# A change to a kernel

A Trainium2 kernel in raw Bass. Each change is traced through the code before it is run; then its result is given, and at the end why.

## The inputs

From the reference program:

~~~python
D_MODEL = 1024
BATCH = 1
SEQ = 512
DEPTH = 2
N_META = 16
CHUNK = 128
EPS = 1e-6
SSD_HEADS = 16
SSD_HEAD_DIM = 64
SSD_INNER = SSD_HEADS * SSD_HEAD_DIM
SSD_GROUPS = 4
SSD_STATE = 128
SSD_CONV = 4
SSD_XBC = SSD_INNER + 2 * SSD_GROUPS * SSD_STATE
RET_HEADS = 4
RET_QK_DIM = 256
RET_V_DIM = 256
RET_QK_WIDTH = RET_HEADS * RET_QK_DIM
RET_WIDTH = RET_HEADS * RET_V_DIM
SB_HEADS = 16
SB_HEAD_DIM = 64
SB_WIDTH = SB_HEADS * SB_HEAD_DIM
LRU_WIDTH = 1024
LRU_BLOCKS = 8
LRU_BLOCK = LRU_WIDTH // LRU_BLOCKS
LRU_CONV = 4
LRU_C = 8.0
FFN_DIM = 2816
FFN_CONV = 3
MIX0_IN = SSD_INNER + SSD_XBC + SSD_HEADS + 2 * RET_QK_WIDTH + 2 * RET_WIDTH
MIX0_OUT = SSD_INNER + RET_WIDTH
MIX1_IN = 3 * SB_WIDTH + 2 * LRU_WIDTH
MIX1_OUT = SB_WIDTH + LRU_WIDTH
kernel_name = 'hybrid_ssd_retention_stickbreak_rglru_block'
~~~

The reference program's inputs, by name, type and shape:

~~~text
x: float32 [1, 512, 1024]
meta_tokens: float32 [16, 1024]
l0_mix_norm: float32 [1024]
l0_w_in: float32 [1024, 7184]
l0_ssd_conv_w: float32 [4, 2048]
l0_ssd_conv_b: float32 [2048]
l0_ssd_dt_bias: float32 [16]
l0_ssd_a_log: float32 [16]
l0_ssd_d: float32 [16]
l0_ssd_norm: float32 [1024]
l0_ret_norm: float32 [1024]
l0_w_out: float32 [2048, 1024]
l0_ffn_norm: float32 [1024]
l0_ffn_w_in: float32 [1024, 5632]
l0_ffn_conv_w: float32 [3, 5632]
l0_ffn_conv_b: float32 [5632]
l0_ffn_w_out: float32 [2816, 1024]
l1_mix_norm: float32 [1024]
l1_w_in: float32 [1024, 5120]
l1_lru_conv_w: float32 [4, 1024]
l1_lru_conv_b: float32 [1024]
l1_lru_wa: float32 [8, 128, 128]
l1_lru_ba: float32 [1024]
l1_lru_wx: float32 [8, 128, 128]
l1_lru_bx: float32 [1024]
l1_lru_lambda: float32 [1024]
l1_w_out: float32 [2048, 1024]
l1_ffn_norm: float32 [1024]
l1_ffn_w_in: float32 [1024, 5632]
l1_ffn_conv_w: float32 [3, 5632]
l1_ffn_conv_b: float32 [5632]
l1_ffn_w_out: float32 [2816, 1024]
final_norm: float32 [1024]
~~~

## The kernel

This version passes the check below. Parts that the changes do not touch are left out, as marked.

~~~python
import concourse.bass as bass
from concourse import mybir
from contextlib import ExitStack
P = 128
D_MODEL, SEQ, N_META = 1024, 512, 16
T = SEQ + N_META
H2 = T // 2
KD = D_MODEL // P
EPS = 1e-6
SSD_HEADS, SSD_GROUPS, HEAD = 16, 4, 64
HPG = SSD_HEADS // SSD_GROUPS
RET_HEADS = 4
# ... lines 13 to 71 left out
def build(nc, x_h, vec_h, cst_h, dec_h, w_dt, w_ssd, w_ret, w_out0, w_fi0, w_fo0, w_l1, w_out1, w_fi1, w_fo1,
# ... lines 73 to 76 left out
    with ctx:
# ... lines 78 to 100 left out
        with scope() as mix:
# ... lines 102 to 137 left out
            with scope() as s3:
# ... lines 139 to 154 left out
                lt, lb = (sb(n, [P, T], f32, s3) for n in ("lt", "lb"))
# ... lines 156 to 170 left out
        sp_ = ctx.enter_context(nc.psum_tensor("small", [P, 4, 512], f32))
# ... lines 172 to 204 left out
        xc_done, gates_done, tri_done, la_done, lb_done, root1_done = (
            sem(n) for n in ("xc_done", "gates_done", "tri_done", "la_done", "lb_done", "root1_done"))
        z_done, l_done, spf_done, suf_done, w_done, pv_done, so_done = (
            sem(n) for n in ("z_done", "l_done", "spf_done", "suf_done", "w_done", "pv_done", "so_done"))
        tvs_done, svtok_done, tso_done, ysb_done, gu_done, gth_done, ylru_done = (
            sem(n) for n in ("tvs_done", "svtok_done", "tso_done", "ysb_done", "gu_done", "gth_done", "ylru_done"))
# ... lines 211 to 215 left out
        def _(sp):
            def unit(w, src, kt=KD):
                wait_count(sp, lo_done, w.v - 1)
                sp.dma_start(raw[w.par][:, 0:kt * P], src).then_inc(raw_in[w.par], 16)
            for c in range(KD // 2):
                sp.dma_start(hT[:, 2 * c:2 * c + 2, :], x_h[:, 2 * c:2 * c + 2, :]).then_inc(h_in[c], 16)
                if c == 0:
                    unit(At(0, 0, 0), w_dt[0])
            unit(At(0, 0, 1), w_ssd[0])
            for c in range(1, 6):
                unit(At(6, 0, W_SSD + c), w_ssd[c])
            with sp.Fori(1, SSD_GROUPS) as g:
                for c in range(6):
                    unit(At(6, g, W_SSD + c), w_ssd[6 * g + c])
            for c in range(8):
                unit(At(8, 0, W_RET + c), w_ret[c])
            with sp.Fori(1, RET_HEADS) as r:
                for c in range(8):
                    unit(At(8, r, W_RET + c), w_ret[8 * r + c])
            def stream(base, n, src, kt=KD):
                with sp.Fori(0, n // 2) as i:
                    for s in range(2):
                        unit(At(2, i, base + s), src[2 * i + s], kt)
# ... lines 239 to 241 left out
            def l1_pair(i):
                for b in range(2):
                    for c in range(5):
# ... lines 245 to 250 left out
                        unit(At(10, i, W_L1 + 5 * b + c), w_l1[10 * i + 5 * b + c])
# ... lines 252 to 262 left out
        def _(pe):
# ... lines 264 to 393 left out
                def tile(i, s, first_pair):
                    for kh in range(per):
                        gemm(At(2 * per, i, wb + per * s + kh), At(2, i, tb + s), rhs_hi, rhs_lo, k0=kh * kt, kt=kt,
                             first=kh == 0, last=kh == per - 1, ready=ready if first_pair and s == 0 else None)
                for s in range(2):
                    tile(0, s, True)
                with pe.Fori(1, KD // 2) as i:
                    for s in range(2):
                        tile(i, s, False)
            def ffn_in(wb, tb, n):
                for s in range(2):
                    hgemm(At(2, 0, wb + s), At(2, 0, tb + s), ready=(nlo_done, KD * n) if s == 0 else None,
                          after=norm_behind(n) if s == 0 else None)
                with pe.Fori(1, KF) as i:
                    for s in range(2):
                        hgemm(At(2, i, wb + s), At(2, i, tb + s))
            project(W_OUT0 + KD, T_OUT0 + KD, y_hi, y_lo, KD, (ylo_done, KD), per=1)
            ffn_in(W_FI0, T_FI0, 1)
            project(W_FO0, T_FO0, hid_hi, hid_lo, KH, (hlo_done, 0))
            def scores(n, b, e):
                rows = slice(HEAD * e, HEAD * (e + 1))
                causal([ks[b][rows, :]], [qs[b][rows, :]], None, once=True)
                for j, _, _, bk, c0, _ in (PIECES[0], *PIECES[2:]):
                    ins = pe.matmul(sp_[0:SZ[j], bk, c0:c0 + SZ[j]], ident_b[0:SZ[j], 0:SZ[j]],
                                    never[0:SZ[j], 0:SZ[j]], start=False, stop=True, skip_group_check=True)
                ins.then_inc(z_done, 1)
            def suffix(n, e):
                head = 2 * n + e
                if e == 0:
                    pe.wait_ge(svtok_done, n + 1)
                for k, (bk, c0, w, at) in enumerate(OWN_BANKS):
                    pe.wait_ge(sphi_done, 3 * head + k + 1)
                    pe.matmul(sp_[:, bk, c0:c0 + w], neg_r[:, 0, :], sp_hi[:, at:at + w], start=False, stop=True,
                              skip_group_check=True)
                pe.wait_ge(spf_done, head + 1)
                for bk, c0, w, at in OWN_BANKS:
                    pe.matmul(sp_[:, bk, c0:c0 + w], neg_r[:, 0, :], sp_lo[:, at:at + w], start=False, stop=True,
                              skip_group_check=True)
                pe.wait_ge(lathi_done, 3 * head + 3)
                for bk, c0, w, _, part in LATER_BANKS:
                    pe.matmul(sp_[:, bk, c0:c0 + w], neg_r[:, 1, :], later_hi[part][:, 0:w], start=False, stop=True,
                              skip_group_check=True)
                pe.wait_ge(latlo_done, 3 * head + 3)
                for bk, c0, w, _, part in LATER_BANKS:
                    ins = pe.matmul(sp_[:, bk, c0:c0 + w], neg_r[:, 1, :], later_lo[part][:, 0:w], start=False,
                                    stop=True, skip_group_check=True)
                ins.then_inc(suf_done, 1)
            def values(n, e):
                pe.wait_ge(w_done, 2 * n + e + 1)
                wait_count(pe, so_done, 2 * n + e)
                mix_values(wts[e], lambda j: sv_tok[0:SZ[j], j, HEAD * e:HEAD * (e + 1)],
                           lambda i: sp_[0:SZ[i], 3, HEAD * i:HEAD * (i + 1)], pv_done)
            def heads_out(n):
                pe.wait_ge(so_done, 2 * n + 2)
                for i in range(NT):
                    dst = sp_[:, 3, P * i:P * (i + 1)] if i < 4 else sp_[:, 1, 32:32 + SZ[4]]
                    ins = pe.transpose(dst, so_tok[0:SZ[i], i, :], ident[0:SZ[i], 0:SZ[i]])
                ins.then_inc(tso_done, 1)
            def gates(n, b, half_n):
                pe.wait_ge(xc_done, n + 1)
                pe.wait_ge(gw_in[b], 16 * (half_n + 1))
                for gate, (b0, b1, c1) in enumerate(((0, 1, 0), (2, 1, 16))):
                    pe.matmul(sp_[:, b0, 0:512], gw[b][:, gate * P:(gate + 1) * P], xc[:, 0:512],
                              start=True, stop=True)
                    ins = pe.matmul(sp_[:, b1, c1:c1 + 16], gw[b][:, gate * P:(gate + 1) * P], xc[:, 512:T],
                                    start=True, stop=True)
                ins.then_inc(gates_done, 1)
            def v_out(n):
                wait_count(pe, ysb_done, n)
                for i in range(4):
                    pe.transpose(sp_[:, 3, P * i:P * (i + 1)], vs[:, P * i:P * (i + 1)], ident)
                for e, (bk, c0) in enumerate(V_LAST):
                    ins = pe.matmul(sp_[0:SZ[4], bk, c0:c0 + HEAD], vs[:, 512:T], ident[:, HEAD * e:HEAD * (e + 1)],
                                    start=True, stop=True)
                ins.then_inc(tvs_done, 1)
            def l1_small(i, b, unit, k):
                n = 2 * i + b
                before = not (isinstance(n, int) and n == 0)
                if (unit, k) == (0, 3) and before:
                    values(n - 1, 1)
                if (unit, k) == (0, 7):
                    if before:
                        heads_out(n - 1)
                    gates(n, b, i)
                if (unit, k) == (1, 3):
# ... lines 479 to 487 stand in the diff
                if (unit, k) == (4, 7):
                    suffix(n, 1)
            def l1_block(i, b, ready=None):
                for c in range(5):
                    def after(k):
                        l1_small(i, b, c, k)
                    hgemm(At(10, i, W_L1 + 5 * (b + 1) + c), At(10, i, T_L1 + 5 * (b + 1) + c),
                          ready=ready if c == 0 else None, after=after)
            for c in range(5):
                hgemm(At(10, 0, W_L1 + c), At(10, 0, T_L1 + c), ready=(nlo_done, 2 * KD) if c == 0 else None,
                      after=norm_behind(2) if c == 0 else None)
            for b in range(2):
                l1_block(0, b)
            with pe.Fori(1, 3) as i:
                for b in range(2):
                    l1_block(i, b)
            l1_block(3, 0)
            l1_block(3, 1, ready=(ylo_done, 2 * KD))
            for c in range(5, 8):
                def after(k):
                    if c == 5 and k == 3:
                        values(7, 1)
                    if c == 5 and k == 7:
                        heads_out(7)
                hgemm(At(0, 0, W_OUT1 + c), At(0, 0, T_OUT1 + c), after=after)
            project(W_OUT1 + KD, T_OUT1 + KD, y_hi, y_lo, KD, (ylo_done, 3 * KD), per=1)
            ffn_in(W_FI1, T_FI1, 3)
            project(W_FO1, T_FO1, hid_hi, hid_lo, KH, (hlo_done, KF))
            sum_squares(4)
        @block.scalar
        def _(act):
            ch = Chain(act, a_seq)
            def split_hi(w, kt=KD):
                act.wait_ge(raw_in[w.par], 16 * (w.half + 1))
                wait_count(act, unit_done, w.v - 1)
                act.activation(whi[w.par][:, 0:kt * P], raw[w.par][:, 0:kt * P], ACT.Copy).then_inc(hi_done, 1)
                act.wait_ge(hi_done, w.v + 1)
            def gained(n, m):
                act.activation(hn_hi[:, m, :], hT[:, m, :], ACT.Copy, scale=pcol(NORMS[n], m)).then_inc(nhi_done, 1)
            def square(n, m, s):
                wait_count(act, acc_done, KD * n + m - 1)
                act.activation(sq[:, s, :], hT[:, m, :], ACT.Square).then_inc(sq_done, 1)
            def root(n):
                act.wait_ge(ssq_done, n + 1)
                act.activation(halves(rstd[:]), sp_[:, 0:2, 0:H2], ACT.Sqrt, scale=1.0 / D_MODEL,
                               bias=eps_col[:, 0:1]).then_inc(root_done, 1)
            act.dma_start(vec[:], vec_h).then_inc(vec_in, 16)
            act.dma_start(cst[:], cst_h[:, 0:5 * P]).then_inc(const_in, 16)
            act.wait_ge(vec_in, 16)
            for m in range(KD):
                if m % 2 == 0:
                    act.wait_ge(h_in[m // 2], 16)
                gained(0, m)
                if m == 0:
                    split_hi(At(0, 0, 0))
                square(0, m, m % 2)
            split_hi(At(0, 0, 1))
            split_hi(At(6, 0, W_SSD + 1))
            act.wait_ge(prep_done, 1)
            root(0)
            act.activation(aexp[:], pcol("ssd_alog", rows=16), ACT.Exp).then_inc(aexp_done, 1)
            split_hi(At(6, 0, W_SSD + 2))
            act.wait_ge(dtx_done, 1)
            ch.link(act.activation(dtl, dtx, ACT.Abs))
            ch.link(act.activation(dtl, dtl, ACT.Exp, scale=-1.0))
            act.activation(dtl, dtl, ACT.Ln, bias=1.0).then_inc(dtl_done, 1)
            def load_bc(g):
                src = cs_d[bass.ds(HPG * g, HPG), :].unsqueeze(0).to_broadcast([P, HPG, T])
                act.dma_start(cs_bc[:], src).then_inc(bc_in, 16)
            def ssd_silu(g):
                act.wait_ge(conv_done, 4 * (g + 1))
                act.activation(xcv[:], xcv[:], ACT.Silu)
                act.wait_ge(pair_free[(T_SSD + 4) % 2], (T_SSD + 4) // 2 + 1 + 3 * g)
                act.activation(zc[:, 0, :], zc[:, 0, :], ACT.Silu)
            def ssd_small(g, step):
                if step == 0:
                    act.wait_ge(pair_free[(T_SSD + 5) % 2], (T_SSD + 5) // 2 + 1 + 3 * g)
                    act.activation(zc[:, 1, :], zc[:, 1, :], ACT.Silu).then_inc(silu_done, 1)
                if step == 1:
                    act.wait_ge(txs_done, g + 1)
# ... lines 568 to 592 left out
                if step == 6:
                    act.wait_ge(tout_done, g + 1)
                    for c in range(2):
                        act.activation(yT[:, 2 * g + c, 0:512], sp_[:, 2 * c, :], ACT.Copy, scale=pcol("ssd_norm", 2 * g + c))
                        ins = act.activation(yT[:, 2 * g + c, 512:T], sp_[:, 2 * c + 1, 0:16], ACT.Copy,
                                             scale=pcol("ssd_norm", 2 * g + c))
# ... lines 599 to 646 left out
                    ssd_small({0: SSD_GROUPS - 2, 6: SSD_GROUPS - 1}[c], 6)
                if c == 6:
                    act.wait_ge(yout_done, SSD_GROUPS)
                    act.dma_start(rope[:], cst_h[:, 5 * P:5 * P + 2 * T].rearrange("p (a t) -> p a t", a=2))\
                       .then_inc(tab_in, 16)
                    act.dma_start(rdec[:], dec_h).then_inc(tab_in, 16)
            ret_gate(0, 0)
            def ret_stage(r):
                for c in range(8):
                    split_hi(At(8, r, W_RET + c + 1))
                    if c == 0:
                        ret_gate(r - 1, 1)
                    if c == 7:
                        ret_gate(r, 0)
                    ret_small(r - 1, c)
            ret_stage(1)
            with act.Fori(2, RET_HEADS) as r:
                ret_stage(r)
            def y_part(dst, tiles, wb):
                for k, y in enumerate(tiles):
                    act.activation(dst[:, k, :], yT[:, y, :], ACT.Copy).then_inc(yhi_done, 1)
                    if k == 3:
                        split_hi(At(0, 0, wb + 1))
            act.wait_ge(unit_done, W_OUT0)
            y_part(hn_hi, EARLY[0], W_OUT0)
            ret_gate(RET_HEADS - 1, 1)
            ret_small(RET_HEADS - 1, 1)
            for c in range(1, 8):
                split_hi(At(0, 0, W_OUT0 + c + 1))
            def project(wb, tb, kt, n, per=2, following=True):
                def tile(i, s, m, last=False):
                    if per == 1 and not last:
                        split_hi(At(2, i, wb + s + 2))
                    if per == 2 and (following or not last):
                        split_hi(At(4, i, wb + 2 * s + 2), KD if last else kt)
                    if per == 2 and not last:
                        split_hi(At(4, i, wb + 2 * s + 3), kt)
                    t = At(2, i, tb + s)
                    act.wait_ge(pair_free[t.par], t.half + 1)
                    square(n, m, s)
                    if following:
                        gained(n, m)
                for s in range(2):
                    tile(0, s, s)
                with act.Fori(1, KD // 2 - 1) as i:
                    for s in range(2):
                        tile(i, s, 2 * i + s)
                tile(KD // 2 - 1, 0, KD - 2)
                tile(KD // 2 - 1, 1, KD - 1, last=True)
            def ffn_in(wb, tb, L):
                def gate(i):
                    act.wait_ge(cg_done, KF * L + i)
                    act.activation(cg[:], cg[:], ACT.Silu).then_inc(sg_done, 1)
                def hid(i):
                    act.wait_ge(hidf_done, KF * L + i)
                    act.activation(hid_hi[:, i - 1, :], hidf[:], ACT.Copy).then_inc(hhi_done, 1)
                split_hi(At(2, 0, wb + 2))
                def pair(i, kt=KD):
                    split_hi(At(2, i, wb + 1))
                    gate(i)
                    split_hi(At(2, i, wb + 2), kt)
                    hid(i)
                pair(1)
                with act.Fori(2, KF - 1) as i:
                    pair(i)
                pair(KF - 1, KH)
                split_hi(At(2, KF, wb + 1), KH)
                gate(KF)
                hid(KF)
            act.wait_ge(yret_done, RET_HEADS)
            y_part(y_hi, LATE[0], W_OUT0 + KD)
            project(W_OUT0 + KD, T_OUT0 + KD, KD, 1, per=1)
            split_hi(At(2, 0, W_FI0 + 1))
            root(1)
            ffn_in(W_FI0, T_FI0, 0)
            project(W_FO0, T_FO0, KH, 2)
            split_hi(At(10, 0, W_L1 + 1))
            root(2)
            act.wait_ge(spl_done, 1)
            ch.link(act.activation(nspt[:], pcol("lru_lam", 0, 8), ACT.Abs))
# ... lines 727 to 733 stand in the diff
                    ins = act.activation(lbuf[:, at:at + w], sp_[:, b, 0:w], ACT.Abs)
# ... lines 735 to 744 stand in the diff
                        act.activation(sp_hi[0:SZ[4], FULL:CAUSAL], spb[0:SZ[4], FULL:CAUSAL], ACT.Copy)
                    act.activation(sp_hi[:, at:at + w], spb[:, at:at + w], ACT.Copy).then_inc(sphi_done, 1)
                act.wait_ge(later_done, 2 * n + e + 1)
                for _, _, w, at, part in LATER_BANKS:
                    act.activation(later_hi[part][:, 0:w], later[:, at:at + w], ACT.Copy).then_inc(lathi_done, 1)
            def load_exp():
                act.activation(idle_a[:, 0:1], eps_col[:], ACT.Exp)
            def weigh(n, e):
                act.wait_ge(suf_done, 2 * n + e + 1)
                wait_count(act, pv_done, 2 * n + e - 1)
                for b, w, at in BANKS:
                    act.activation(wts[e][:, at:at + w], sp_[:, b, 0:w], ACT.Exp)
                act.activation(wts[e][0:SZ[4], FULL:CAUSAL], sp_[0:SZ[4], 2, 416:432], ACT.Exp).then_inc(w_done, 1)
            def l1_gates(n):
                act.wait_ge(gates_done, n + 1)
                wait_count(act, ylru_done, n)
                for dst, gate, (b0, b1, c1) in ((tr, 0, (0, 1, 0)), (ti, 1, (2, 1, 16))):
                    act.activation(dst[:, 0:512], sp_[:, b0, 0:512], ACT.Tanh, scale=0.5, bias=hb_col(gate, n))
                    ins = act.activation(dst[:, 512:T], sp_[:, b1, c1:c1 + 16], ACT.Tanh, scale=0.5,
                                         bias=hb_col(gate, n))
                ins.then_inc(tri_done, 1)
                act.wait_ge(tri_done, n + 1)
                act.activation(lt[:], tr, ACT.Tanh, scale=nsp_col(n), bias=nsp_col(n))
                act.activation(la, tr, ACT.Exp, scale=nsp_col(n), bias=nsp_col(n)).then_inc(la_done, 1)
                act.wait_ge(gu_done, n + 1)
                act.activation(ge, ge, ACT.Tanh, scale=GELU_C).then_inc(gth_done, 1)
            def l1_v(n):
# ... lines 772 to 778 stand in the diff
                ins.then_inc(svtok_done, 1)
            def l1_heads_out(n, following=True):
                act.wait_ge(tso_done, n + 1)
                act.activation(yT[:, n, 0:512], sp_[:, 3, :], ACT.Copy)
                if following:
                    act.wait_ge(gates_done, n + 2)
                act.activation(yT[:, n, 512:T], sp_[:, 1, 32:48], ACT.Copy).then_inc(ysb_done, 1)
            def hb_col(gate, n):
                return hb[:, gate, bass.ds(n, 1)]
            def nsp_col(n):
# ... lines 789 to 794 stand in the diff
                    split_hi(At(10, i, W_L1 + 5 * (b + 1) + c))
                before = not (isinstance(n, int) and n == 0)
                if before:
                    weigh(n - 1, 1)
                if early:
                    act.wait_ge(unit_done, W_OUT1)
                    y_part(hn_hi, EARLY[1], W_OUT1)
# ... lines 802 to 818 stand in the diff
            with act.Fori(1, 3) as i:
                ch.enter(i, 1, 8)
                for b in range(2):
                    l1_block(i, b)
            ch.leave(1, 3)
            l1_block(3, 0)
# ... lines 825 to 830 stand in the diff
            act.wait_ge(ysb_done, 8)
            act.wait_ge(ylru_done, 8)
            y_part(y_hi, LATE[1], W_OUT1 + KD)
            project(W_OUT1 + KD, T_OUT1 + KD, KD, 3, per=1)
            split_hi(At(2, 0, W_FI1 + 1))
            root(3)
            ffn_in(W_FI1, T_FI1, 1)
            project(W_FO1, T_FO1, KH, 4, following=False)
            root(4)
        @block.vector
        def _(ve):
            ch = Chain(ve, v_seq)
            def split_lo(w, kt=KD):
                ve.wait_ge(hi_done, w.v + 1)
                n = slice(0, kt * P)
                ve.tensor_tensor(wlo[w.par][:, n], raw[w.par][:, n], whi[w.par][:, n].bitcast(f32),
                                 ALU.subtract).then_inc(lo_done, 1)
                ve.wait_ge(lo_done, w.v + 1)
            def gained(n, m):
                ve.wait_ge(nhi_done, KD * n + m + 1)
                ve.scalar_tensor_tensor(hn_lo[:, m, :], hT[:, m, :], pcol(NORMS[n], m), hn_hi[:, m, :].bitcast(f32),
                                        ALU.mult, ALU.subtract).then_inc(nlo_done, 1)
            def add_squares(n, m, s, first=False):
                ve.wait_ge(sq_done, KD * n + m + 1)
                if first:
                    wait_count(ve, ssq_done, n)
                    ve.tensor_copy(acc[:], sq[:, s, :]).then_inc(acc_done, 1)
                else:
                    ve.wait_ge(acc_done, KD * n + m)
                    ve.tensor_tensor(acc[:], acc[:], sq[:, s, :], ALU.add).then_inc(acc_done, 1)
            def invert(n):
                ve.wait_ge(root_done, n + 1)
                ve.reciprocal(rstd[:], rstd[:]).then_inc(rstd_done, 1)
                ve.wait_ge(rstd_done, n + 1)
            def evacuate(w, t, dst, scale=None):
                ve.wait_ge(unit_done, w.v + 1)
                if scale is None:
                    ins = ve.tensor_tensor(dst, gout(t.par), halves(rstd[:]), ALU.mult)
                else:
                    ins = ve.scalar_tensor_tensor(dst, gout(t.par), scale, halves(rstd[:]), ALU.mult, ALU.mult)
                ins.then_inc(pair_free[t.par], 1)
            def conv(dst, src, taps, w0, b0, link, done):
                link(ve.tensor_scalar(dst, src[:, taps - 1:taps - 1 + T], w0(taps - 1), b0, ALU.mult, ALU.add))
                for k in range(taps - 2, -1, -1):
                    ins = ve.scalar_tensor_tensor(dst, src[:, k:k + T], w0(k), dst, ALU.mult, ALU.add)
                    if k:
                        link(ins)
                ins.then_inc(done, 1)
            for s in range(2):
                ve.memset(ub[:, s, 0:3], 0.0)
            ve.memset(neg_half[:], -0.5)
            ve.memset(one_row, 1.0)
            ve.memset(eps_col[:], EPS).then_inc(prep_done, 1)
            ve.wait_ge(vec_in, 16)
            for m in range(KD):
                if m % 2 == 0:
                    ve.wait_ge(h_in[m // 2], 16)
                gained(0, m)
                if m == 0:
                    split_lo(At(0, 0, 0))
                add_squares(0, m, m % 2, first=m == 0)
            split_lo(At(0, 0, 1))
            ve.wait_ge(const_in, 16)
            ve.tensor_copy(ident_b[:], ident)
            ve.tensor_copy(never[:], cst[:, 4 * P:5 * P])
            ve.tensor_copy(neg_r[:], cst[:, 2 * P:4 * P].rearrange("p (a c) -> p a c", a=2))
            split_lo(At(6, 0, W_SSD + 1))
            invert(0)
            ve.wait_ge(unit_done, 1)
            ve.tensor_tensor(halves(dtx), gp[0][0:16, :, 0:H2], halves(rstd[0:16, :]),
                             ALU.mult).then_inc(pair_free[0], 1)
            ve.wait_ge(pair_free[0], 1)
            ve.tensor_scalar(dtx, dtx, pcol("ssd_dtb", rows=16), None, ALU.add).then_inc(dtx_done, 1)
            def ssd_tile(g, c):
                w, t = At(6, g, W_SSD + c), At(6, g, T_SSD + c)
                if c >= 4:
                    wait_count(ve, tz_done, g)
                    evacuate(w, t, halves(zc[:, c - 4, :]))
                    return
                wait_count(ve, conv_done, 4 * g + c - 1)
# ... lines 911 to 1140 left out
                def tile(i, s, m, last=False):
                    if per == 1 and not last:
                        split_lo(At(2, i, wb + s + 2))
                    if per == 2 and (following or not last):
                        split_lo(At(4, i, wb + 2 * s + 2), KD if last else kt)
                    if per == 2 and not last:
                        split_lo(At(4, i, wb + 2 * s + 3), kt)
                    add_tile(At(2 * per, i, wb + per * s + per - 1), At(2, i, tb + s), m)
                    add_squares(n, m, s, first=isinstance(m, int) and m == 0)
                    if following:
                        gained(n, m)
# ... lines 1152 to 1218 left out
            def soft(n, e):
                first = 3 * (2 * n + e)
                def add(k):
                    b, w, at = BANKS[2 - k]
                    ve.scalar_tensor_tensor(spb[:, at:at + w], sp_[:, b, 0:w], 0.0, lbuf[:, at:at + w], ALU.max,
                                            ALU.add).then_inc(sum_done, 1)
                ve.wait_ge(l_done, first + 1)
                ve.scalar_tensor_tensor(spb[0:SZ[4], FULL:CAUSAL], sp_[0:SZ[4], 2, 416:432], 0.0,
                                        lbuf[0:SZ[4], FULL:CAUSAL], ALU.max, ALU.add)
                add(0)
                ve.wait_ge(sum_done, first + 1)
                ch.link(ve.tensor_copy(later[:, LATER3:LATER], spb[:, FULL:CAUSAL]))
                ch.link(ve.tensor_tensor(later[:, LATER2:LATER2 + WJ[3]], spb[:, OFF[3]:OFF[3] + WJ[3]],
                                         later[:, LATER3 - P:LATER], ALU.add))
                ch.link(ve.tensor_tensor(later[:, LATER1:LATER1 + WJ[2]], spb[:, OFF[2]:OFF[2] + WJ[2]],
                                         later[:, LATER2 - P:LATER2 + WJ[3]], ALU.add))
                ve.wait_ge(l_done, first + 2)
                add(1)
                ve.wait_ge(sum_done, first + 2)
                ve.tensor_tensor(later[:, 0:WJ[1]], spb[:, OFF[1]:OFF[1] + WJ[1]],
                                 later[:, LATER1 - P:LATER1 + WJ[2]], ALU.add).then_inc(later_done, 1)
                ve.wait_ge(l_done, first + 3)
                add(2)
                for k, (_, _, w, at) in enumerate(OWN_BANKS):
                    ve.wait_ge(sphi_done, first + k + 1)
                    ins = ve.tensor_tensor(sp_lo[:, at:at + w], spb[:, at:at + w], sp_hi[:, at:at + w].bitcast(f32),
                                           ALU.subtract)
                ins.then_inc(spf_done, 1)
                for k, (_, _, w, at, part) in enumerate(LATER_BANKS):
                    ve.wait_ge(lathi_done, first + k + 1)
                    ve.tensor_tensor(later_lo[part][:, 0:w], later[:, at:at + w], later_hi[part][:, 0:w].bitcast(f32),
                                     ALU.subtract).then_inc(latlo_done, 1)
            def take_head(n, e):
                ve.wait_ge(pv_done, 2 * n + e + 1)
                if e == 0:
                    wait_count(ve, tso_done, n)
                c = slice(HEAD * e, HEAD * (e + 1))
                ve.tensor_copy(so_tok[:, 0:4, c], sp_[:, 3, 0:256].rearrange("p (i d) -> p i d", d=HEAD))
                ve.tensor_copy(so_tok[0:SZ[4], 4, c], sp_[0:SZ[4], 3, 256:320]).then_inc(so_done, 1)
            def l1_tile(i, b, c):
                n = 2 * i + b
                w, t = At(10, i, W_L1 + 5 * b + c), At(10, i, T_L1 + 5 * b + c)
                if c < 2:
                    wait_count(ve, z_done, 2 * n - 2)
                if c == 2:
                    wait_count(ve, tvs_done, n)
                if c == 4:
                    wait_count(ve, xc_done, n)
                dst = (qs[b % 2][:], ks[b % 2][:], vs, gt, ubx[:, 3:3 + T])[c]
                evacuate(w, t, halves(dst), SB_SCALE if c == 0 else None)
            def lru_in(i, b):
                n = 2 * i + b
                t = At(10, i, T_L1 + 5 * b + 4)
                ve.wait_ge(pair_free[t.par], t.half + 1)
                wait_count(ve, gates_done, n)
                conv(xc, ubx, 4, lambda k: pcol("lru_cw", 4 * n + k), pcol("lru_cb", n), ch.link, xc_done)
            def gelu_in(n):
                wait_count(ve, ylru_done, n)
                ch.link(ve.tensor_tensor(ge, gt, gt, ALU.mult))
                ch.link(ve.tensor_scalar(ge, ge, 0.044715, 1.0, ALU.mult, ALU.add))
                ve.tensor_tensor(ge, ge, gt, ALU.mult).then_inc(gu_done, 1)
            def lru_var(n):
                ve.wait_ge(la_done, n + 1)
                ve.scalar_tensor_tensor(ti, ti, 1.0, xc, ALU.add, ALU.mult)
                ch.link(ve.tensor_scalar(lb[:], lt[:], -1.0, 1.0, ALU.mult, ALU.add))
                ch.link(ve.reciprocal(lb[:], lb[:]))
                ch.link(ve.scalar_tensor_tensor(lb[:], lt[:], -2.0, lb[:], ALU.mult, ALU.mult))
                ve.tensor_scalar(lb[:], lb[:], 0.0, None, ALU.max).then_inc(lb_done, 1)
            def gelu_out(n):
                ve.wait_ge(gth_done, n + 1)
                ch.link(ve.scalar_tensor_tensor(ge, ge, 1.0, gt, ALU.add, ALU.mult))
            def lru_out(n):
                ve.wait_ge(root1_done, n + 1)
                ch.link(ve.tensor_tensor(lb[:], lb[:], ti, ALU.mult))
                ch.link(ve.tensor_tensor_scan(tr, la, lb[:], 0.0, ALU.mult, ALU.add))
                ve.scalar_tensor_tensor(yT[:, 8 + n, :], ge, 0.5, tr, ALU.mult, ALU.mult).then_inc(ylru_done, 1)
            for c in range(4):
                if c > 0:
                    split_lo(At(10, 0, W_L1 + c + 1))
                l1_tile(0, 0, c)
            split_lo(At(10, 0, W_L1 + 5))
            def l1_block(i, b, early=False):
                n = 2 * i + b
                def split(c):
                    split_lo(At(10, i, W_L1 + 5 * (b + 1) + c))
                def tile(c):
                    if early:
                        add_tile(At(0, 0, W_OUT1 + c), At(0, 0, T_OUT1 + c), c)
                    else:
                        l1_tile(i, b + 1, c)
                l1_tile(i, b, 4)
                if early:
                    y_part(hn_hi, hn_lo, EARLY[1], W_OUT1, 2 * KD)
                    lru_in(i, b)
                else:
                    lru_in(i, b)
                    split(1)
                if not (isinstance(n, int) and n == 0):
                    take_head(n - 1, 1)
                    lru_out(n - 1)
                gelu_in(n)
                split(2)
                tile(0)
# ... lines 1322 to 1335 stand in the diff
                ch.enter(i, 1, 34)
                for b in range(2):
                    l1_block(i, b)
            ch.leave(1, 3)
            l1_block(3, 0)
            l1_block(3, 1, early=True)
            add_tile(At(0, 0, W_OUT1 + 4), At(0, 0, T_OUT1 + 4), 4)
            take_head(7, 1)
            split_lo(At(0, 0, W_OUT1 + 6))
            lru_out(7)
            for c in (5, 6):
                add_tile(At(0, 0, W_OUT1 + c), At(0, 0, T_OUT1 + c), c)
                split_lo(At(0, 0, W_OUT1 + c + 2))
            add_tile(At(0, 0, W_OUT1 + 7), At(0, 0, T_OUT1 + 7), 7)
            y_part(y_hi, y_lo, LATE[1], W_OUT1 + KD, 3 * KD)
            project(W_OUT1 + KD, T_OUT1 + KD, KD, 3, per=1)
            split_lo(At(2, 0, W_FI1 + 1))
            invert(3)
            ffn_in(W_FI1, T_FI1, 1)
            project(W_FO1, T_FO1, KH, 4, following=False)
            invert(4)
            for m in range(KD):
                ve.scalar_tensor_tensor(yT[:, m, :], hT[:, m, :], pcol("final", m), rstd[:], ALU.mult,
                                        ALU.mult).then_inc(final_done, 1)
        @block.gpsimd
        def _(po):
            ch = Chain(po, g_seq)
            def await_count(sem_, n, k=0):
                po.wait_ge(sem_, n)
                po.tensor_tensor(idle_g[:, k:k + 1], eps_col[:], eps_col[:], ALU.mult)
            def mask(buf, done):
                for j in range(NT):
                    blk = buf[0:SZ[j], OFF[j]:OFF[j] + SZ[j]]
                    ins = po.affine_select(out=blk, in_=blk, compare_op=ALU.is_ge, fill=0.0, base=0,
                                           pattern=[[1, SZ[j]]], channel_multiplier=-1)
                ins.then_inc(done, 1)
            po.wait_ge(prep_done, 1)
            with po.Fori(0, SSD_GROUPS) as g:
                ch.enter(g, 0, 1)
                for h in range(HPG):
                    await_count(e_done, HPG * g + h + 1, h)
                    mask(dec[h % 2], es_done)
                await_count(ysq_done, g + 1, 4)
                po.tensor_scalar(rs_tok[:, 0:4], ssq_tok[:, 0:4], 1.0 / 256, EPS, ALU.mult, ALU.add)
                ch.link(po.tensor_scalar(rs_tok[0:SZ[4], 4:5], ssq_tok[0:SZ[4], 4:5], 1.0 / 256, EPS, ALU.mult, ALU.add))
                po.tensor_tensor(rs_tok[:, 0:4], rs_tok[:, 0:4], neg_half[:, 0:4], ALU.pow)
                po.tensor_tensor(rs_tok[0:SZ[4], 4:5], rs_tok[0:SZ[4], 4:5], neg_half[0:SZ[4], 4:5],
                                 ALU.pow).then_inc(yrs_done, 1)
            ch.leave(0, SSD_GROUPS)
            po.wait_ge(prep_done, 2)
            with po.Fori(0, RET_HEADS) as r:
                ch.enter(r, 0, 1)
                await_count(mv_done, r + 1, 5)
                po.tensor_scalar(ret_rs[:, 0:4], mv[:, 0:4, 1], 1.0, EPS, ALU.mult, ALU.add)
                ch.link(po.tensor_scalar(ret_rs[0:SZ[4], 4:5], mv[0:SZ[4], 4:5, 1], 1.0, EPS, ALU.mult, ALU.add))
                po.tensor_tensor(ret_rs[:, 0:4], ret_rs[:, 0:4], ret_nh[:, 0:4], ALU.pow)
                po.tensor_tensor(ret_rs[0:SZ[4], 4:5], ret_rs[0:SZ[4], 4:5], ret_nh[0:SZ[4], 4:5],
                                 ALU.pow).then_inc(rrs_done, 1)
            ch.leave(0, RET_HEADS)
def kernel(**inputs):
    import numpy as np
    import concourse.bacc as bacc
    from concourse.bass_utils import run_bass_kernel_spmd as run
    a = {k: np.asarray(v) for k, v in inputs.items()}
    def units(w, cols, kts):
        res = []
        for c in cols:
            k0 = 0
            for kt in kts:
                blk = w[k0 * P:(k0 + kt) * P, c:c + P]
                res.append(blk.reshape(kt, P, P).transpose(1, 0, 2).reshape(P, kt * P))
                k0 += kt
        return np.ascontiguousarray(np.stack(res))
    def per_channel(v):
        v = v.reshape(-1, v.shape[-1])
        return v.reshape(v.shape[0], -1, P).transpose(2, 1, 0).reshape(P, -1)
    def rows(v):
        res = np.zeros((P, 1), np.float32)
        res[:v.size, 0] = v
        return res
# ... lines 1416 to 1468 left out
~~~

## The check

Each version is built for the chip and then run in the instruction-level simulator with its race detector on. The run must end, and the outputs must be finite and agree with the reference within bounds. A version can fail by a data race, a semaphore race, a deadlock, NaN or inf, wrong values, a read of memory that it has not written, or a refusal by the build. The simulator fills memory that was never written with NaN and refuses most reads of bytes that still belong to an earlier tile.

## Change 1, to the kernel above

~~~diff
--- before.py
+++ after.py
@@ -479,9 +479,9 @@
                     pe.wait_ge(tri_done, n + 1)
                     v_out(n)
                     scores(n, b, 0)
-                if (unit, k) == (3, 0):
+                if (unit, k) == (3, 1):
                     suffix(n, 0)
-                if (unit, k) == (3, 3):
+                if (unit, k) == (3, 4):
                     pe.wait_ge(w_done, 2 * n + 1)
                     scores(n, b, 1)
                     values(n, 0)
@@ -727,7 +727,7 @@
             ch.link(act.activation(nspt[:], nspt[:], ACT.Exp, scale=-1.0))
             act.activation(nspt[:], nspt[:], ACT.Ln, bias=1.0).then_inc(spl_ln, 1)
             act.wait_ge(spl_done, 2)
-            def soft(n, e, split_between):
+            def soft(n, e, between, behind):
                 act.wait_ge(z_done, 2 * n + e + 1)
                 act.activation(lbuf[0:SZ[4], FULL:CAUSAL], sp_[0:SZ[4], 2, 416:432], ACT.Abs)
                 for b, w, at in reversed(BANKS):
@@ -735,10 +735,11 @@
                 ch.link(ins)
                 act.activation(lbuf[0:SZ[4], FULL:CAUSAL], lbuf[0:SZ[4], FULL:CAUSAL], ACT.Exp, scale=-1.0)
                 ch.link(act.activation(lbuf[:, 0:FULL], lbuf[:, 0:FULL], ACT.Exp, scale=-1.0))
-                split_between()
+                between()
                 act.activation(lbuf[0:SZ[4], FULL:CAUSAL], lbuf[0:SZ[4], FULL:CAUSAL], ACT.Ln, bias=1.0)
                 for b, w, at in reversed(BANKS):
                     act.activation(lbuf[:, at:at + w], lbuf[:, at:at + w], ACT.Ln, bias=1.0).then_inc(l_done, 1)
+                behind()
                 for k, (b, w, at) in enumerate(reversed(BANKS)):
                     act.wait_ge(sum_done, 3 * (2 * n + e) + k + 1)
                     if b == 2:
@@ -772,7 +773,7 @@
                 act.wait_ge(tvs_done, n + 1)
                 wait_count(act, pv_done, 2 * n)
                 act.activation(sv_tok[:, 0:4, :], sp_[:, 3, :].rearrange("p (i c) -> p i c", c=P), ACT.Copy)
-                act.wait_ge(z_done, 2 * n + 1)
+            def l1_v_last(n):
                 for e, (bk, c0) in enumerate(V_LAST):
                     ins = act.activation(sv_tok[0:SZ[4], 4, HEAD * e:HEAD * (e + 1)], sp_[0:SZ[4], bk, c0:c0 + HEAD],
                                          ACT.Copy)
@@ -789,6 +790,10 @@
                 return nsp[:, bass.ds(n, 1)]
             for c in range(1, 5):
                 split_hi(At(10, 0, W_L1 + c + 1))
+            def lru_root(n):
+                act.wait_ge(lb_done, n + 1)
+                act.activation(lb[:], lb[:], ACT.Sqrt, scale=0.25).then_inc(root1_done, 1)
+                load_exp()
             def l1_block(i, b, early=False):
                 n = 2 * i + b
                 def split(c):
@@ -802,17 +807,17 @@
                 else:
                     split(1)
                 if before:
+                    lru_root(n - 1)
                     l1_heads_out(n - 1)
                 l1_gates(n)
                 split(2)
                 l1_v(n)
-                soft(n, 0, lambda: split(3))
-                split(4)
+                soft(n, 0, lambda: split(3), lambda: l1_v_last(n))
                 load_exp()
                 weigh(n, 0)
-                soft(n, 1, lambda: split(5))
-                act.wait_ge(lb_done, n + 1)
-                act.activation(lb[:], lb[:], ACT.Sqrt, scale=0.25).then_inc(root1_done, 1)
+                split(4)
+                soft(n, 1, lambda: None, lambda: None)
+                split(5)
                 load_exp()
             for b in range(2):
                 l1_block(0, b)
@@ -825,6 +830,7 @@
             l1_block(3, 1, early=True)
             weigh(7, 1)
             split_hi(At(0, 0, W_OUT1 + 6))
+            lru_root(7)
             l1_heads_out(7, following=False)
             split_hi(At(0, 0, W_OUT1 + 7))
             split_hi(At(0, 0, W_OUT1 + 8))
@@ -1322,14 +1328,14 @@
                 split(3)
                 tile(1)
                 soft(n, 0)
+                lru_var(n)
                 split(4)
-                lru_var(n)
                 tile(2)
                 gelu_out(n)
                 take_head(n, 0)
+                soft(n, 1)
+                tile(3)
                 split(5)
-                tile(3)
-                soft(n, 1)
             for b in range(2):
                 l1_block(0, b)
             with ve.Fori(1, 3) as i:
~~~

### Trace

1. The hunks in order:
- PE: `suffix(n, 0)` moves from (3,0) to (3,1), and the `w_done` wait, `scores(n, b, 1)` and `values(n, 0)` move from (3,3) to (3,4). This touches `sp_` banks 0 to 3.
- ACT `soft`: `split_between` becomes `between`, and `behind()` is added after the three Ln groups.
- ACT `l1_v`: its tail becomes `l1_v_last`, and the `z_done` wait is dropped. This touches the V_LAST cells of `sp_` and `sv_tok`.
- ACT: the new `lru_root` holds the `lb_done` wait, the Sqrt on `lb`, `root1_done`, and `load_exp`.
- ACT `l1_block`: `lru_root(n - 1)` goes before `l1_heads_out`, `weigh(n, 0)` goes before `split(4)`, and `split(5)` follows `soft(n, 1)`.
- ACT tail: `lru_root(7)` is added.
- DVE: `lru_var` moves before `split(4)`, and `soft(n, 1)` moves before `tile(3)` and `split(5)`.

2. Can PE, ACT and DVE block each other in unit 3? For n=0, unit 3 needs `split(3)`. ACT issues it inside `soft(0, 0)`, and DVE issues it before `tile(1)`. DVE `tile(1)` also frees the output pair of unit 3's parity, and it precedes `soft(0, 0)` on DVE. At k=1, `suffix(0, 0)` waits for `svtok_done` 1, `sphi_done` 1 to 3, `spf_done` 1, `lathi_done` 3 and `latlo_done` 3. All come from the two `soft(0, 0)` bodies and from `behind()`. None needs `split(4)`. ACT `weigh(0, 0)` then sees `suf_done` 1 and gives `w_done` 1. PE at k=4 passes and gives `z_done` 2 and `pv_done` 1. No cycle.

3. Does unit 4 starve? ACT `split(4)` needs `unit_done` through unit 2, which is past. It sits before ACT `soft(0, 1)`. DVE does `lru_var` (`la_done` 1 was given in `l1_gates(0)`), `split(4)`, then `tile(2)`, which frees unit 4's pair. `take_head(0, 0)` needs `pv_done` 1. DVE `soft(0, 1)` needs `l_done` 4 to 6, and ACT `soft(0, 1)` needs only `z_done` 2 and DVE's `sum_done` and `later_done`. At (4,7), `suffix(0, 1)` waits for `spf_done` 2, which neither `tile(3)` nor `split(5)` precedes any longer. DVE `tile(3)` needs unit 3 complete. ACT `split(5)` needs `unit_done` through unit 3. DVE `split(5)` waits for that hi half. The next block's unit 0 then has both halves. Closed.

4. Does the late Sqrt block the next block? In block n=1, ACT runs `weigh(0, 1)`, `split(1)`, `lru_root(0)` (`lb_done` 1, given in block 0), `l1_heads_out(0)`, then `l1_gates(1)` with `ylru_done` 1. DVE runs `take_head(0, 1)` and then `lru_out(0)` with `root1_done` 1. PE `values(0, 1)` at (0,3) needs `w_done` 2, from `weigh(0, 1)`. Every wait points backward, and `ylru_done` 1 comes after the Sqrt that precedes its own ACT wait. At n=3 (i=1, b=1) the values are `lb_done` 3, `root1_done` 3 and `ylru_done` 3, the same pattern.

5. In the last block, n=7, DVE's `y_part` precedes `lru_out(6)`. ACT places its `y_part` before `lru_root(6)`, and it has no dependence on `root1_done`. The EARLY list is left out, but the diff leaves both engines' position of `y_part` relative to the production of `ylru` 6 unchanged: `lru_out(6)` was already after it on DVE. At the end, `weigh(7, 1)`, `split_hi(W_OUT1 + 6)` and `lru_root(7)` give `root1_done` 8, and DVE's `lru_out(7)` waits for 8. There are eight roots and eight uses.

6. Is `lb` or `lt` overwritten early? DVE writes `lb` next in `lru_out(n-1)`, after its wait for `root1_done` n, and then in `lru_var(n)`. ACT's `lt` and `tr` writes in `l1_gates(n)` follow `ylru_done` n, which is after DVE's `lru_var(n-1)` read. `xc` is rewritten by `lru_in(n+1)`, behind the `ch.link` waits of `lru_var(n)` on DVE, which follow its read of `xc`. `gt` is rewritten by `tile(3)`, after `gelu_out(n)`, as before.

7. Are the soft buffers safe with `soft(n, 1)` earlier? ACT writes `sp_hi` and `later_hi` for e=1 after `weigh(n, 0)` waited for `suf_done` 2n+1, so PE's reads are over. DVE writes `sp_lo` and `later_lo` after `take_head(n, 0)`, whose `pv_done` 2n+1 follows `suffix(n, 0)` through `w_done`. `lbuf` is rewritten by Abs after ACT waited for `sum_done` 6n+3, behind DVE's last add. The three DVE adds cover the three Ln increments.

8. Chain counts: ACT `ch.enter(i, 1, 8)` is two links per `soft`, two softs, two blocks = 8. `lru_root` and `l1_v_last` link nothing. DVE keeps the same set of links, only reordered, so 34 stays.

9. `l1_v_last` without its own `z_done` wait: does it race with PE scores in the same bank? It runs inside `soft(n, 0)`, which began with `act.wait_ge(z_done, 2 * n + e + 1)`, the same value 2n+1. PE's next writes there are `suffix(n, 0)`, behind `svtok_done` n+1, now incremented by the last of these copies. The `sv_tok` overwrite is still behind `wait_count(act, pv_done, 2 * n)`, and readers in `values` come after `svtok_done` on PE. The bank 3 read in `l1_v` is earlier on the ACT FIFO. No write race.

10. Does DVE touch the same banks during `l1_v_last`? V_LAST's definition is left out, but `v_out` fills bank 3 with 512 columns, so the cells lie in banks 0 to 2 of `sp_`. The three Ln groups have released `l_done` by then, so DVE's `add(1)` (bank 1) and `add(2)` (bank 0), or a late `add(0)` (bank 2), can read while ACT copies rows 0 to 15. Before the change the copies preceded every `l_done`, so this is a newly unordered pair. Both are reads of different columns. PSUM data cannot be altered by it in a memory-order sense, yet the Trainium skill's PSUM page counts ACT-read against DVE-read on one bank × quadrant as `PSUM_COLLISION` on silicon. Here the check is a simulator with a race detector, and whether it reports read against read is not settled by the printed lines. This stays open as the one real risk.

11. Are the new operands legal? Sqrt on `lb` in SBUF and the copies from PSUM by ACT are the old instructions moved. `lru_root(n - 1)` with a register n uses waits of value n, like `l1_heads_out(n - 1)`. `lb_done` is given in every block before the block that waits. `load_exp` writes only scratch.

12. Weighing: no wait cycle, no overwritten buffer, and counts balanced over first, middle and last blocks. The riskiest new access is the `l1_v_last` read. Against PE it is closed by the `z_done` wait at the top of `soft` and by `pe.wait_ge(svtok_done, n + 1)`. Against DVE's adds only a read-with-read overlap in a bank remains, which changes no value and would fail only under a detector that treats two readers as a bank conflict. The forecast is a pass, with a data race by bank conflict as the alternative.

Verdict before the run: it passes the check (chance of passing: 73 in 100).

### Result

The version failed with a data race.

~~~text
PsumBankConflict: PSUM bank conflict (core 0): DVE READ(small) and the earlier Activation READ(small) both use PSUM bank 6, partitions 0-31, and nothing orders them: the earlier instruction is Activation instruction #417 and engine DVE is only synchronized with Activation instructions through #413.
Prior Instruction I-9449 : ACT Activation out=[dt.float32@sv_tok_set+576:[[640, 16], [1, 64]]] in=[dt.float32@small_set+1456:[[2048, 16], [1, 64]], 0, 1, 0] func=ActivationFunctionType.Copy  update:S[svtok_done]++1
Current Instruction I-12443 : DVE TensorScalarPtr wait:S[l_done]>=1 out=[dt.float32@spb_set+1344:[[1360, 16], [1, 16]]] in=[dt.float32@small_set+1440:[[2048, 16], [1, 16]], 0, dt.float32@lbuf_set+1344:[[1360, 16], [1, 16]]] op0=AluOpType.max reverse0=False op1=AluOpType.add reverse1=False apply_transpose=False is_tensor_scalar_addr=False is_scalar_tensor_tensor=True is_tensor_tensor_scan=False negate_second_output=False 
~~~

## Trying a fix

Step 10 holds. The Activation read at `small` 1456 is bank 2, column 432, in `l1_v_last`; the DVE read at 1440 is column 416, behind `l_done` 1. DVE knows Activation only through #413, not #417. The copies must precede the first `l_done`.

~~~diff
--- before.py
+++ after.py
@@ -737,8 +737,8 @@
                 ch.link(act.activation(lbuf[:, 0:FULL], lbuf[:, 0:FULL], ACT.Exp, scale=-1.0))
                 between()
+                behind()
                 act.activation(lbuf[0:SZ[4], FULL:CAUSAL], lbuf[0:SZ[4], FULL:CAUSAL], ACT.Ln, bias=1.0)
                 for b, w, at in reversed(BANKS):
                     act.activation(lbuf[:, at:at + w], lbuf[:, at:at + w], ACT.Ln, bias=1.0).then_inc(l_done, 1)
-                behind()
                 for k, (b, w, at) in enumerate(reversed(BANKS)):
                     act.wait_ge(sum_done, 3 * (2 * n + e) + k + 1)
~~~

Both copies now come before every Ln of `soft(n, 0)`, so each `l_done` value orders them ahead of DVE's bank reads. They still follow the `z_done` wait, and `suffix(n, 0)` still waits for `svtok_done`. No wait, increment or chain link is added, so the counts stay and no cycle appears. What remains is a second fault from the moved Sqrt or the reordered DVE calls, hidden until now; the traced waits make that unlikely. Chance of passing: 87 in 100.

The patched version passed the check.

The run confirms that the order of copies, Ln groups and DVE reads now holds in the simulator; the patched version was not run on a chip. The patch cures the fault. It gives up the overlap of `l1_v_last` with DVE's work after `l_done`, since the first Ln now follows both copies. "The copies must precede the first `l_done`" is too strong: a DVE wait on `svtok_done` before its first read would also order the pair.

## Why change 1 failed

The rule is that two engines may not access one PSUM bank and quadrant unless something orders them, two reads included. Before the change the copies stood in `l1_v`, ahead of the whole of `soft(n, 0)`, and ACT is strict FIFO, so the first Ln increment covered them. A chip could be harmed: the Trainium skill's PSUM page says that colliding reads mostly return wrong data, which needs the accesses to overlap in time.

The trace in hindsight. Step 10 found the pair, including "a late `add(0)` (bank 2)", and cited the PSUM page's `PSUM_COLLISION`, but left it open as "the one real risk" after noting that "Both are reads of different columns". Step 12 then said that the overlap "changes no value" and forecast a pass. The PSUM page includes reads against reads and disjoint columns, and says that colliding reads mostly get wrong data, so "changes no value" does not hold for a chip, and the pair should have decided the verdict.

Step 10 named only the three adds. The read reported is the `416:432` one before `add(0)`, behind the same wait for `first + 1`, the first of the three Ln increments.

Step 9 was sound in its narrow claim about PE, since `z_done` at the top of `soft` has the same value, and it left DVE to step 10. Steps 2 to 4 found no wait cycle, and the patched version, which keeps the rest of the change, ran to the end.

To carry over. When a PSUM access moves behind the instruction whose increment releases another engine, check every access which that increment admits to the same bank and quadrant, and count two reads that nothing orders as a conflict, even on disjoint columns.
